# A change to a kernel

A Trainium2 kernel in raw Bass. Each change is traced through the code before it is run; then its result is given, and at the end why.

## The inputs

From the reference program:

~~~python
D_MODEL = 1024
BATCH = 1
SEQ = 1024
DEPTH = 1
D_MIX = D_MODEL
D_LRU = D_MIX // 2
LRU_BLOCKS = 8
LRU_BLOCK = D_LRU // LRU_BLOCKS
LRU_C = 8.0
CONV_W = 4
CONV_LEFT = 2
N_ATT_HEADS = 4
D_ATT = D_MIX - D_LRU
HEAD_DV = D_ATT // N_ATT_HEADS
HEAD_DK = HEAD_DV // 2
QK_W = N_ATT_HEADS * 2 * HEAD_DK
D_IN_PROJ = 2 * D_LRU + 2 * QK_W + D_ATT
SPLITS = [D_LRU, 2 * D_LRU, 2 * D_LRU + QK_W, 2 * D_LRU + 2 * QK_W]
N_BUCKETS = 32
MAX_DISTANCE = 128
Q_BLOCK = 128
N_EXPERTS = 16
EC_FACTOR = 2
D_FF_EXPERT = D_MODEL
EPS = 1e-6
D_PLE = 256
D_MIX_2 = 2 * D_MODEL
D_SSM = D_MIX_2 // 2
D_CONF = D_MIX_2 - D_SSM
SSM_HEAD_DIM = 64
SSM_HEADS = D_SSM // SSM_HEAD_DIM
SSM_GROUPS = 2
SSM_HPG = SSM_HEADS // SSM_GROUPS
SSM_STATE = 128
SSM_CONV_K = 4
CHUNK = 128
CONF_K = 31
LN_EPS = 1e-5
RMS_EPS = 1e-5
COLS = (D_SSM,
        D_SSM,
        SSM_GROUPS * SSM_STATE,
        SSM_GROUPS * SSM_STATE,
        SSM_HEADS,
        2 * D_CONF,
        D_CONF)
def setup_inputs(seed=0):
    out = dict(first_inputs(seed))
    for name, value in second_inputs(seed + 1).items():
        if name != "x":
            out[name + "_2"] = value
    return out
def setup_inputs(seed=0):
    import zlib
    import numpy as np
    out = dict(_drawn_inputs(seed))
    spreads = {}
    factors = {'lru_b_a': 2.707,
     'g_q': 8.0,
     'g_k': 8.0,
     'lambda_qk': 4.237,
     'g_attn_out': 6.791,
     'rel_bias': 4.001,
     'g_norm2': 3.363}
    for name, (base, spread) in spreads.items():
        noise = np.random.default_rng([zlib.crc32(name.encode()), seed]).standard_normal(out[name].shape)
        drawn = base * np.exp(spread * noise) if base else spread * noise
        out[name] = jnp.asarray(drawn.astype(out[name].dtype))
    for name, factor in factors.items():
        out[name] = (out[name] * factor).astype(out[name].dtype)
    return out
~~~

## The kernel

This version passes the check below. Parts that the changes do not touch are left out, as marked.

~~~python
import math
import numpy as np
import concourse.bass as bass
from concourse import mybir
from contextlib import ExitStack
F32 = mybir.dt.float32
F32R = mybir.dt.float32r
U32 = mybir.dt.uint32
ALU = mybir.AluOpType
ACT = mybir.ActivationFunctionType
AX = mybir.AxisListType
P = 128
D = 1024
S = 1024
KD = D // P
NT = S // P
HALF = 512
EPS = 1e-6
NLRU = 4
# ... lines 20 to 27 left out
SH = 16
HPG = 8
CONF_K = 31
COL_Z, COL_B, COL_DT, COL_GLU, COL_GATE = 1024, 2048, 2560, 2576, 4624
ALPHA = 2.0 ** 0.25
LN_EPS = 1e-5
NU = 3
# ... lines 35 to 40 left out
def program(nc, A, one_hot, out):
    def dram(name, shape):
        return nc.dram_tensor(name, shape, F32, kind="Internal").ap()
    bias_rows = dram("bias_rows", (HEADS, P * HALF))
    tokens_acc = dram("tokens_acc", (S, D))
    ffn_in = dram("ffn_in", (S, D))
    h_emb = dram("h_emb", (S, D))
    spill = dram("spill", (28, P, S))
    cs_rows = dram("cs_rows", (P, P))
    ple_rows = dram("ple_rows", (S, D))
    def cols(w, c0, n=HALF):
        return w[:, c0:c0 + n].rearrange("(k p) n -> p k n", p=P)
    w_mod, w_in, w_out = A["w_mod"][0], A["w_in"][0], A["w_out"][0]
    w_in2, w_out2, w_gate = A["w_in_2"][0], A["w_out_2"][0], A["w_ple_gate_2"][0]
# ... lines 55 to 61 stand in the diff
    units += [cols(w_out, HALF * u) for u in range(2)]
    U_GATE2 = len(units)
    units += [cols(w_mod, HALF * u) for u in range(10, 12)]
    U_MOE = len(units)
    def expert_units(e, names):
        return [A[w][0][e, HALF * kh:HALF * kh + HALF].rearrange("(k p) n -> p k n", p=P)
                for w in names for kh in range(2)]
    units += expert_units(0, ("w1", "w3"))
    for e in range(1, E):
        units += expert_units(e, ("w1", "w3")) + expert_units(e - 1, ("w2",))
    units += expert_units(E - 1, ("w2",))
    U_IN2 = len(units)
    IN2 = ("glu0", "glu1", "cg0", "glu2", "bc0", "glu3", "xs0", "xs1", "cg1", "z0", "z1")
# ... lines 75 to 81 stand in the diff
    U_PLE = len(units)
    units += [cols(w_gate, HALF * n) for n in range(2)]
    U_END = len(units)
    ctx = ExitStack()
    with ctx:
        def sb(name, shape, dt=F32):
            return ctx.enter_context(nc.sbuf_tensor(name, shape, dt))
        first_block_sems = []
        def sem(name, kept=False):
            s = nc.alloc_semaphore(name=name)
            if not kept:
                first_block_sems.append(s)
            return s
        W_BASE = -(-nc.sbuf_base // 64) * 64
        W = sb("W", [P, NU, KD * HALF])
        ring = [W[:, s, :].rearrange("p (k n) -> p k n", k=KD) for s in range(NU)]
        ring_low = nc.alloc_sbuf_tensor_at("ring_low", [P, NU, KD, HALF], F32R, offset=W_BASE)
# ... lines 99 to 146 left out
        VROWS = 42
# ... lines 148 to 156 left out
        MOE_SLOTS = 6
        w_ready = [sem(f"w_ready{s}", kept=True) for s in range(MOE_SLOTS)]
# ... lines 159 to 187 left out
        def send_units(sync, end):
            while sent[0] < min(end, U_END):
                u = sent[0]
                send_unit(sync, u)
                sent[0] += 1
        def send_unit(sync, u):
            s, was = home_of(u), [v for v in range(u) if home_of(v) == home_of(u)]
            if was:
                sync.wait_ge(*used_at[was[-1]])
# ... lines 197 to 205 stand in the diff
            return sum(32 if isinstance(units[v], tuple) else 16 for v in range(u + 1) if home_of(v) == home_of(u))
        def home_of(u):
            if U_MOE <= u < U_IN2:
                q = (u - U_MOE) % MOE_SLOTS
                return (U_MOE + q) % NU if q < NU else q
            if u < U_IN:
                return (0, 2)[u % 2]
            if u == U_GATE2 + 1:
                return (U_OUT + 1) % NU
            return (U_OUT2 + (u - U_OUT2) % 2) % NU if u >= U_OUT2 else u % NU
        def unit(pe, u):
            pe.wait_ge(w_ready[home_of(u)], unit_level(u))
            return ring[home_of(u)]
        def moe_slot(s):
            return W[:, s, :].rearrange("p (k n) -> p k n", k=4) if s < NU else tiles(26 + 4 * (s - NU), 4)
# ... lines 221 to 225 left out
        GROUPS = 4
# ... lines 227 to 244 left out
        group_ready = sem("group_ready")
# ... lines 246 to 254 left out
        def mod_product(pe, w, bank):
            for k in range(KD // GROUPS):
                for g in range(GROUPS):
                    kg = KD // GROUPS * g + k
                    ins = nc.tensor.matmul(Q[P // 4 * g:P // 4 * g + P // 4, bank, :], c_bc[:, kg], w[:, kg],
                                           start=k == 0, stop=k == KD // GROUPS - 1)
            ins.then_inc(mod_mm, 1)
        def small_loads(queue):
            def col(dst, v):
                queue.dma_start(dst, v, allow_slow_non_contiguous=True).then_inc(small_in, 16)
                n_small.append(1)
# ... lines 266 to 268 left out
            for d in range(2):
                for g, name in enumerate(("lru_b_a", "lru_b_x")):
# ... lines 271 to 290 left out
        h1_high, h1_low = rounded("h1_high", 16, [P, KD, S]), rounded("h1_low", 0, [P, KD, S])
        FEATURES = 16
        feature_home = [12, 13, 32, 15, 33] + [(12, 13, 32)[f % 3] for f in range(FEATURES - 5)]
        in_high = {t: rounded(f"in_high{t}", t, [P, KD, P]) for t in (12, 13, 15, 32, 33)}
        v_high = [rounded(f"v_high{t}", t, [P, 2, HALF]) for t in (14, 32, 12, 13)]
        U_V = U_IN + 4
        def feature_parts(f):
            s, c0 = (U_IN + f // 4) % NU, P * (f % 4)
            return ring[s][:, :, c0:c0 + P], in_high[feature_home[f]][:], ring_low[:, s, :, c0:c0 + P]
# ... lines 300 to 305 stand in the diff
        xc_ready = sem("xc_ready")
        gates_ready = sem("gates_ready")
        ratio_ready = sem("ratio_ready")
# ... lines 309 to 315 stand in the diff
        def feature_at(f):
            return f if f < 4 else 4 + 3 * (f - 4) if f < 4 + STEPS else 4 + 3 * STEPS + f - 4 - STEPS
        for i in range(4):
            used_at[U_IN + i] = (proj_mm, feature_at(4 * i + 3) + 1)
        used_at[U_V] = (proj_mm, 40)
        def pair_free(pe, n):
            if n >= 4:
                who = readers[n - 4]
                pe.wait_ge(proj_v if who == "v" else proj_s, readers[:n - 3].count(who))
        with nc.Block() as block:
            @block.sync
            def _(sync):
# ... lines 328 to 331 left out
                for u in (0, 1, U_IN, 2, 3, U_IN + 1, U_IN + 2):
                    send_unit(sync, u)
                sent[0] = U_IN + NU
                sync.wait_ge(h_scaled, KD)
                for d in range(2):
                    for g, name in enumerate(("lru_w_a", "lru_w_x")):
                        for half in range(2):
                            src = A[name][0, d].rearrange("(b two) c n -> two c b n", two=2)[half]
                            sync.dma_start(gate_w[DK * half:DK * half + DK, 2 * d + g], src).then_inc(gate_in, 16)
                send_units(sync, U_GATE1 + NU)
            @block.gpsimd
            def _(pool):
                g_link(nc.gpsimd.memset(ones[:], 1.0))
                g_link(nc.gpsimd.affine_select(out=ident[:], in_=ones[:], compare_op=ALU.is_equal, fill=0.0,
                                               base=0, pattern=[[-1, P]], channel_multiplier=1))
                g_link(nc.gpsimd.affine_select(out=tri[:], in_=ones[:], compare_op=ALU.is_ge, fill=0.0,
                                               base=0, pattern=[[1, P]], channel_multiplier=-1))
                nc.gpsimd.memset(eps_col, EPS).then_inc(consts, 1)
                nc.gpsimd.memset(eps5_col, LN_EPS).then_inc(consts, 1)
# ... lines 351 to 356 stand in the diff
            def _(pe):
                def turn_x(t):
                    pe.wait_ge(rows_ready, t + 1)
                    if t >= 2:
                        pe.wait_ge((tr_even, tr_odd)[t % 2], t // 2)
                    for k in range(KD):
                        ins = nc.tensor.transpose(Q[:, 2 * (t % 2) + k // 4, P * (k % 4):P * (k % 4) + P],
                                                  x_sb[:, t, P * k:P * k + P], ident[:])
                    ins.then_inc(tr_mm, 1)
                def turn_part(u):
                    pe.wait_ge(mod_copied, u + 1)
                    j0 = KD * (u % 2) + KD // 2 * (u // 2)
                    for j in range(j0, j0 + KD // 2):
                        ins = nc.tensor.matmul(Q[:, 7, 4 * KD + j:4 * KD + j + 1],
                                               mod_part[j // KD][:, P * (j % KD):P * (j % KD) + P], group_row[:, 0:1],
                                               start=True, stop=True)
                    ins.then_inc(cols_mm, 1)
                def three(bank, w_high, w_low, h_high, h_low, first, last):
                    nc.tensor.matmul(bank, w_high, h_high, start=first, stop=False)
                    nc.tensor.matmul(bank, w_low, h_high, start=False, stop=False)
# ... lines 377 to 383 stand in the diff
                        at = slice(HALF * half, HALF * half + HALF)
                        for k in range(KD):
                            ins = three(Q[:, 2 * (n % 4) + half, :], high[:, k], low[:, k],
                                        h1_high[:, k, at], h1_low[:, k, at], k == 0, k == KD - 1)
                    ins.then_inc(proj_mm, 1)
                def gates(j):
                    m, d = divmod(j, 2)
                    pe.wait_ge(xc_ready, m + 1)
# ... lines 392 to 397 left out
                                ins = nc.tensor.matmul(Q[rows, 2 * (n % 4) + half, :], gate_w[rows, 2 * d + g, m],
                                                       xc[rows, m, HALF * half:HALF * half + HALF],
                                                       start=True, stop=True)
                        ins.then_inc(proj_mm, 1)
                def first_of_all():
                    _, high, low = feature_parts(0)
                    parts = ((high, h1_high), (low, h1_high), (high, h1_low))
                    pe.wait_ge(in_high_ready, 1)
# ... lines 406 to 412 stand in the diff
                            nc.tensor.matmul(Q[:, half, :], w[:, 0], h[:, 0, HALF * half:HALF * half + HALF],
# ... lines 414 to 420 stand in the diff
                        ins = three(Q[:, 2 * f + half, :], high[:, k], low[:, k],
                                    h1_high[:, k, at], h1_low[:, k, at], k == 0, k == KD - 1)
                    if k == KD - 1:
                        ins.then_inc(proj_mm, 1)
                pe.wait_ge(consts, 2)
                pe.wait_ge(row_in, 48)
                nc.tensor.transpose(Q[:, 7, 0:4 * KD], row_stack, ident[0:4 * KD, 0:4 * KD]).then_inc(row_tr, 1)
                for t in range(6):
                    turn_x(t)
                pe.wait_ge(c_ready, 2)
# ... lines 431 to 440 stand in the diff
                first_of_all()
                early(1, 0)
                early(2, 0)
                mod_product(pe, unit(pe, 2), 6)
                pe.wait_ge(h1_low_ready, 2)
                for f in range(3):
                    early(f, 1)
                turn_part(2)
                mod_product(pe, unit(pe, 3), 6)
# ... lines 450 to 463 left out
                    feature(4 + j)
                    if j == 0:
                        pe.wait_ge(gate_in, 8 * 16)
                    gates(j)
                for f in range(4 + STEPS, FEATURES):
                    feature(f)
                for t in range(NT):
                    n = 32 + t
# ... lines 472 to 478 stand in the diff
                                    high[:, k % 2], low[:, k % 2], k == 0, k == KD - 1)
                    ins.then_inc(proj_mm, 1)
            @block.vector
            def _(dve):
                def copy_part(u):
                    dve.wait_ge(mod_mm, u + 1)
                    nc.vector.tensor_copy(mod_part[u % 2][:, HALF * (u // 2):HALF * (u // 2) + HALF],
                                          Q[:, (4, 5, 6, 6)[u], :]).then_inc(mod_copied, 1)
# ... lines 487 to 495 left out
                def scaled(k):
                    nc.vector.tensor_scalar(h_whole[:, k], hT[:, k], mod_cols[:, KD + k:KD + k + 1],
                                            mod_cols[:, k:k + 1], ALU.mult, ALU.add).then_inc(h_scaled, 1)
                def h_rest(k):
                    dve.wait_ge(h1_high_ready, k + 1)
                    nc.vector.tensor_tensor(h1_low[:, k], h_whole[:, k], h1_high[:, k].bitcast(F32), ALU.subtract)\
                        .then_inc(h1_low_ready, 1)
                def in_rest(f):
                    dve.wait_ge(in_high_ready, f + 1)
                    src, high, low = feature_parts(f) if f < FEATURES else v_parts(f - FEATURES)
                    nc.vector.tensor_tensor(low, src, high.bitcast(F32), ALU.subtract).then_inc(in_low_ready, 1)
# ... lines 507 to 522 left out
                def recurrence(j):
# ... lines 524 to 537 left out
                    lru_level.append(counts["v"])
# ... lines 539 to 544 left out
                    dve.wait_ge(rstd_ready, t + 1)
                    v_link(nc.vector.reciprocal(rstd[:, t:t + 1], rstd[:, t:t + 1]))
                    nc.vector.tensor_scalar_mul(x_sb[:, t], x_sb[:, t], rstd[:, t:t + 1]).then_inc(rows_ready, 1)
                    if t % 2:
                        dve.wait_ge(tr_mm, t)
                        nc.vector.tensor_copy(hT[:, :, P * (t - 1):P * t],
                                              bank2(0).rearrange("p (k n) -> p k n", k=KD)).then_inc(tr_even, 1)
                for u in range(2):
                    copy_part(u)
# ... lines 554 to 567 stand in the diff
                copy_part(3)
                in_rest(3)
                add_rows(1)
                for k in range(KD // 2, KD):
                    scaled(k)
                    if k > KD // 2:
                        h_rest(k - 1)
                h_rest(KD - 1)
                in_rest(4)
# ... lines 577 to 591 left out
                in_rest(5)
                in_rest(6)
                conv(1)
                copy_x(3)
                for j in range(STEPS):
# ... lines 597 to 599 left out
                    in_rest(7 + j)
                in_rest(FEATURES - 1)
                for p in range(KD // 2):
                    in_rest(FEATURES + p)
# ... lines 604 to 607 left out
            @block.scalar
            def _(act):
                def h_first(k):
                    act.wait_ge(h_scaled, k + 1)
                    nc.scalar.activation(h1_high[:, k], h_whole[:, k], ACT.Copy).then_inc(h1_high_ready, 1)
                def in_first(f):
                    if f < FEATURES:
                        u, (src, high, _) = U_IN + f // 4, feature_parts(f)
                        done = 0 if f < 5 else 3 if f < 8 else feature_at(f - 3) + 1
# ... lines 617 to 623 stand in the diff
                def evacuate(f):
                    n = feature_at(f)
                    act.wait_ge(proj_mm, n + 1)
                    if f < 8:
                        nc.scalar.activation(z_gelu[f - 4], bank2(n % 4), ACT.Gelu_apprx_tanh).then_inc(proj_s, 1)
                    else:
                        nc.scalar.activation(qk[:, f - 8], bank2(n % 4), ACT.Copy).then_inc(proj_s, 1)
                def gates(j):
                    m, d = divmod(j, 2)
                    if j:
                        act.wait_ge(v_done, lru_level[j - 1])
                    for g, dst in enumerate((t_r, t_i)):
# ... lines 636 to 638 left out
                        nc.scalar.activation(dst, bank2(n % 4), ACT.Sigmoid, bias=lru_b[:, b0:b0 + 1])\
                            .then_inc(proj_s, 1)
                    act.wait_ge(proj_s, 3 * j + 3)
                    c0 = NLRU * d + m
                    nc.scalar.activation(t_a, t_r, ACT.Exp, scale=c8[:, c0:c0 + 1])
                    nc.scalar.activation(t_t, t_r, ACT.Tanh, scale=c8n[:, c0:c0 + 1])
                    nc.scalar.activation(t_r, t_r, ACT.Exp, scale=c16[:, c0:c0 + 1]).then_inc(gates_ready, 1)
# ... lines 646 to 659 left out
                    nc.scalar.activation(tiles(24), x_sb[:, t], ACT.Square, accum_out=ssq[:, t:t + 1])\
                        .then_inc(ssq_ready, 1)
                    act.wait_ge(ssq_ready, t + 1)
                    nc.scalar.activation(rstd[:, t:t + 1], ssq[:, t:t + 1], ACT.Sqrt, bias=eps_col, scale=1.0 / D)\
                        .then_inc(rstd_ready, 1)
                    if t in (3, 5, 7):
                        read_turn(t - 2)
                read_turn(NT - 1)
# ... lines 668 to 675 stand in the diff
                    h_first(k)
                in_first(4)
                act.wait_ge(small_in, 16 * len(n_small))
                e_ = lam_tmp[:, 0:2 * NLRU]
                s_link(nc.scalar.activation(e_, lam_col, ACT.Abs))
                nc.scalar.activation(e_, e_, ACT.Exp, scale=-1.0).then_inc(lam_exp, 1)
                for f in (5, 6):
                    in_first(f)
# ... lines 684 to 690 left out
                in_first(FEATURES - 1)
                for f in range(5 + STEPS, FEATURES):
                    evacuate(f)
                    if f == 5 + STEPS:
                        in_first(FEATURES)
                    in_first(FEATURES + f - 4 - STEPS)
# ... lines 697 to 719 left out
        y_high = [rounded(f"ylru_high{m}", t, [P, S]) for m, t in enumerate((6, 7, 8, 9))]
        y_low = rounded("ylru_low", 34, [P, NLRU, S])
        ylru_high_ready, ylru_low_ready = sem("ylru_high_ready", kept=True), sem("ylru_low_ready", kept=True)
        def y_rest(dve, m):
            dve.wait_ge(ylru_high_ready, m + 1)
            nc.vector.tensor_tensor(y_low[:, m], y_lru[:, m], y_high[m][:].bitcast(F32), ALU.subtract)\
# ... lines 726 to 736 left out
        with nc.Block() as block:
# ... lines 738 to 748 left out
            def _(pool):
                def choose(a, base, pattern, per_row):
# ... lines 751 to 753 left out
                    made.append(1)
# ... lines 755 to 770 left out
            def _(pe):
# ... lines 772 to 781 left out
                def next_vector(i):
                    row_product(i)
                    if i < 5:
                        mod_product(pe, unit(pe, U_GATE1 + i + 1), 5)
# ... lines 786 to 808 left out
                mod_product(pe, unit(pe, U_GATE1), 5)
# ... lines 810 to 842 left out
            def _(act):
                def part(i):
# ... lines 845 to 877 left out
                part(0)
# ... lines 879 to 884 left out
                part(1)
# ... lines 886 to 892 left out
                part(2)
# ... lines 894 to 899 left out
                part(3)
                far(0)
                added(3)
                part(4)
                far(1)
                added(4)
                part(5)
# ... lines 907 to 910 left out
            def _(dve):
# ... lines 912 to 942 left out
                v_link(nc.vector.tensor_tensor(lam[:, 0:1], lam_pr[:, 2:3], lam_pr[:, 3:4], ALU.subtract))
# ... lines 944 to 977 left out
        SPARE = (U_OUT + 2) % NU
        W1_EARLY = rounded("out_high1", 10, [P, KD // 2, HALF])
        out_high_ready, out_low_ready = sem("out_high_ready"), sem("out_low_ready")
        def out_parts(n, k):
            s = (U_OUT + n) % NU
            high = ring_low[:, SPARE, k % 4 if n else k] if n == 0 or k >= KD // 2 else W1_EARLY[:, k]
            return ring[s][:, k], high, ring_low[:, s, k]
        def out_first(act, n, k):
            act.wait_ge(w_ready[(U_OUT + n) % NU], unit_level(U_OUT + n))
            src, high, _ = out_parts(n, k)
            nc.scalar.activation(high, src, ACT.Copy).then_inc(out_high_ready, 1)
        def out_rest(dve, n, k):
            dve.wait_ge(out_high_ready, KD * n + k + 1)
            src, high, low = out_parts(n, k)
            nc.vector.tensor_tensor(low, src, high.bitcast(F32), ALU.subtract).then_inc(out_low_ready, 1)
# ... lines 993 to 1132 left out
        PLE_SLOT = U_OUT % NU
# ... lines 1134 to 1156 left out
        with nc.Block() as block:
# ... lines 1158 to 1181 left out
            def _(pe):
                def three(n, t, k):
                    bank, at = Q[:, (NT * n + t) % 4, :], slice(P * t, P * t + P)
                    _, w_high, w_low = out_parts(n, k)
                    high, low = (y_high[k][:], y_low[:, k]) if k < NLRU else (att_high[:, k - NLRU], att_low[:, k - NLRU])
                    nc.tensor.matmul(bank, high[:, at], w_high, start=k == 0, stop=False)
                    nc.tensor.matmul(bank, high[:, at], w_low, start=False, stop=False)
                    return nc.tensor.matmul(bank, low[:, at], w_high, start=False, stop=k == KD - 1)
# ... lines 1190 to 1262 left out
                for i in range(2):
                    mod_product(pe, unit(pe, U_GATE2 + i), 0)
# ... lines 1265 to 1321 left out
            def _(pool):
                pool.dma_start(dt_w[:], w_in2[:, COL_DT:COL_DT + SH].rearrange("(k p) e -> p k e", p=P),
# ... lines 1324 to 1338 left out
            def _(dve):
# ... lines 1340 to 1354 left out
                def head_rest(h):
                    dve.wait_ge(att_high_ready, h + 1)
                    nc.vector.scalar_tensor_tensor(att_low[:, h], bank2(2 + h % 2), go_col,
                                                   att_high[:, h].bitcast(F32), ALU.mult, ALU.subtract)\
# ... lines 1359 to 1396 left out
                nc.vector.tensor_tensor(aff, raw, top.broadcast_to((P, 2, HT, E)), ALU.subtract).then_inc(shifted, 1)
# ... lines 1398 to 1414 left out
                v_link(nc.vector.tensor_tensor(best_f, top_f[0:E], late_f, ALU.subtract))
# ... lines 1416 to 1424 left out
        w_high = [rounded(f"w_high{j}", f, [P, 2, D]) for j, f in enumerate((8, 10, 14, 16))]
        w_low = [rounded(f"w_low{j}", f, [P, 2, D]) for j, f in enumerate((18, 20, 22, 24))]
# ... lines 1427 to 1436 left out
        def nth(r, j):
            return j if isinstance(r, int) and r == 0 else r * CPE + (j - (CPE - UP))
        def place_of(r, j):
            return j if isinstance(r, int) and r == 0 else j + UP
        def low_level(r, j):
            return low_v, nth(r, j) + 1
        def weights_in(r, j):
            q = place_of(r, j) // 2
            level = unit_level(U_MOE + q)
            level = level if isinstance(r, int) and r == 0 else r * 16 + (level - 16)
            return w_ready[home_of(U_MOE + q)], level
# ... lines 1448 to 1488 left out
        w2_high = [rounded(f"w2_high{j}", f, [P, KD, P]) for j, f in enumerate((32, 7))]
        folded = tiles(2)[:, 0:S // GROUPS]
# ... lines 1491 to 1500 left out
        for name in IN2:
            kind, m = name[:-1], int(name[-1])
            if kind == "glu":
# ... lines 1504 to 1506 left out
        at_z5 = order.index(("z", 5))
        order[at_z5:at_z5] = [("mean", 0), ("mean", 1)]
        at_z6 = order.index(("z", 6))
        order[at_z6:at_z6] = [("var", 0), ("var", 1)]
        order.insert(order.index(("gate", 1)), ("dt", 0))
        order.insert(order.index(("gate", 3)), ("turn", 0))
        place = {what: n for n, what in enumerate(order)}
# ... lines 1514 to 1516 left out
        for i in range(len(chunks) + 4):
            if 0 <= i - 2 < len(chunks) and chunks[i - 2][0] in ("bc", "xs"):
                act_list.append(("first", chunks[i - 2]))
            if i < len(chunks):
                act_list.append(("high", i))
            for p in (i - 3, i - 2):
                if 0 <= p < len(chunks) and (chunks[p][0] in ("bc", "xs")) == (p == i - 3) and chunks[p][0] != "value":
                    act_list.append(("step", chunks[p]))
        at_z7 = act_list.index(("high", chunks.index(("z", 7))))
# ... lines 1526 to 1528 left out
        v_level = {w: i + 1 for i, w in enumerate(vector_reads)}
        s_level = {w: i + 1 for i, w in enumerate(scalar_steps)}
# ... lines 1531 to 1536 left out
        DT_AT = chunks.index(("dt", 0))
# ... lines 1538 to 1540 left out
        FOLD = S // GROUPS
        conf_scaled, conf_act = sem("conf_scaled"), sem("conf_act")
        cg_in, cg_used = [sem(f"cg_in{j}") for j in range(4)], sem("cg_used")
        for i, name in enumerate(IN2):
            kind, m = name[:-1], int(name[-1])
            last = ("value", 2 * m + 1) if kind == "glu" else (kind, 4 * m + 3)
            used_at[U_IN2 + i] = (in2_mm, place[last] + 1)
        def split_of2(i):
            if chunks[i][0] == "dt":
                return dt_w[:], w2_high[i % 2][:, :, 0:SH], w2_high[i % 2][:, :, SH:2 * SH]
            u, c0 = chunk_of(chunks[i])
            return ring[u % NU][:, :, c0:c0 + P], w2_high[i % 2][:], ring_low[:, u % NU, :, c0:c0 + P]
        def short_dst(what):
            return bc_conv[:, what[1]] if what[0] == "bc" else stage[staged.index(what) % 2]
        def chunk_of(what):
            kind, m = what
            if kind in ("gate", "value"):
                return U_IN2 + IN2.index(f"glu{m // 2}"), P * (m % 2) + (256 if kind == "gate" else 0)
            return U_IN2 + IN2.index(f"{kind}{m // 4}"), P * (m % 4)
# ... lines 1560 to 1566 left out
        spare, spare2 = (W[:, (U_OUT2 + j) % NU, :].rearrange("p (j n) -> p j n", j=4) for j in (2, 1))
        decayed = [spare2[:, 0], tiles(2), spare[:, 0]]
        conf_sq = [tiles(0), tiles(1), tiles(3), tiles(5), tiles(37)] + [spare2[:, j] for j in (0, 2, 3)]
        W2_Z6 = (32, 7)[chunks.index(("z", 6)) % 2]
# ... lines 1571 to 1602 left out
        def product2(pe, n, i, k, halves):
            if chunks[i][0] == "dt":
                high, low, rows = w2_high[i % 2][:, :, 0:SH], w2_high[i % 2][:, :, SH:2 * SH], slice(0, SH)
            else:
                u, c0 = chunk_of(chunks[i])
                high, low, rows = w2_high[i % 2][:], ring_low[:, u % NU, :, c0:c0 + P], slice(0, P)
            for w, x in ((high, hT_high), (high, hT_low), (low, hT_high)):
                for half in halves:
                    ins = nc.tensor.matmul(Q[rows, 2 * pair_of(n) + half, :], w[:, k],
                                           x[:, k, HALF * half:HALF * half + HALF],
                                           start=k == 0 and w is high and x is hT_high,
                                           stop=k == KD - 1 and w is low)
            return ins
        def high_part2(act, i):
            src, high, _ = split_of2(i)
            if chunks[i][0] != "dt":
                u = chunk_of(chunks[i])[0]
                act.wait_ge(w_ready[u % NU], unit_level(u))
            if i >= 2:
                act.wait_ge(in2_mm, place[chunks[i - 2]] + 1)
            nc.scalar.activation(high, src, ACT.Copy).then_inc(split_high, 1)
        def low_part2(dve, i):
            src, high, low = split_of2(i)
            dve.wait_ge(split_high, i + 1)
            nc.vector.tensor_tensor(low, src, high.bitcast(F32), ALU.subtract).then_inc(split_low, 1)
        with nc.Block() as block:
            @block.sync
            def _(sync):
                for u in range(MOE_SLOTS, UPE * E):
# ... lines 1632 to 1636 left out
                    sync.dma_start(moe_slot(s), units[U_MOE + u]).then_inc(w_ready[s], 16)
# ... lines 1638 to 1640 left out
                send_units(sync, U_IN2 + NU - 1)
# ... lines 1642 to 1650 left out
                send_units(sync, U_IN2 + NU)
# ... lines 1652 to 1656 left out
            def _(pe):
# ... lines 1658 to 1667 left out
                def product(r, j, bank, high, low):
                    pe.wait_ge(*low_level(r, j))
                    wh, wl = split_of(r, j)
                    for k in range(2):
                        kx = 2 * (j % 4) + k
                        for x, w in ((high, wh), (high, wl), (low, wh)):
                            for n in range(2):
                                ins = nc.tensor.matmul(Q[:, bank + n, :], x[:, kx], w[:, k, HALF * n:HALF * n + HALF],
                                                       start=kx == 0 and x is high and w is wh,
                                                       stop=kx == KD - 1 and x is low)
# ... lines 1678 to 1717 left out
                def turn_vecs():
                    pe.wait_ge(small2_in, 16 * (4 + NT + 8))
                    for m in range(12):
                        bank, c0 = 5 + 2 * (m // 6), VROWS * (m % 6)
                        ins = nc.tensor.transpose(Q[:, bank, c0:c0 + VROWS], stack[:, P * m:P * m + P],
# ... lines 1723 to 1755 left out
            def _(act):
# ... lines 1757 to 1760 left out
                def rounded_turn(dst):
                    return nc.scalar.activation(dst[:], bank2(3).rearrange("p (k n) -> p k n", k=KD), ACT.Copy)
                def high(r, j):
                    if j % 2 == 0:
                        act.wait_ge(*weights_in(r, j))
                    if not (isinstance(r, int) and r == 0 and j < NB_C):
# ... lines 1767 to 1829 left out
            def _(dve):
                def low_part(t):
                    dve.wait_ge(emb_T, t + 1)
                    cols_t = slice(P * t, P * t + P)
                    nc.vector.tensor_tensor(hT_low[:, :, cols_t], bank2(t % 2).rearrange("p (k n) -> p k n", k=KD),
                                            hT_high[:, :, cols_t].bitcast(F32), ALU.subtract).then_inc(emb_T_low, 1)
# ... lines 1836 to 1845 left out
                def low(r, j):
                    wh, wl = split_of(r, j)
                    dve.wait_ge(high_ready, nth(r, j) + 1)
                    nc.vector.tensor_tensor(wl[:], chunk_src(r, j), wh[:].bitcast(F32), ALU.subtract).then_inc(low_v, 1)
                def low_turn(dst, high):
                    return nc.vector.tensor_tensor(dst[:], bank2(3).rearrange("p (k n) -> p k n", k=KD),
                                                   high[:].bitcast(F32), ALU.subtract)
# ... lines 1853 to 1867 left out
                def outputs(e, first=False, pair=2):
                    gate = gval[:, e:e + 1] if isinstance(e, int) else gval[:, bass.ds(e, 1)]
                    dve.wait_ge(moe_mm, CPE * E if isinstance(e, int) and e == E - 1 else nth(e + 1, CPE - 1) + 1)
# ... lines 1871 to 1874 left out
                def round_(r, second=False, third=False, last=False):
                    for j in (4, 5):
                        low(r, j)
                    if not second:
                        outputs(r - 2, first=third)
                    low(r, 6)
                    turned_h(r - 1)
                    for j in (7, 8, 9, 10, 11):
                        low(r, j)
                    if not last:
                        turned_x(r + 1)
                    low(r + 1, 0)
                    hidden(r)
                    for j in (1, 2) if last else (1, 2, 3):
                        low(r + 1, j)
                for j in (0, 1):
                    low(0, j)
                turned_x(0)
                for j in (2, 3, 4, 5, 6, 7):
                    low(0, j)
                for j in range(2):
                    low(1, j)
                hidden(0, first=True)
                turned_x(1)
                for j in (2, 3):
                    low(1, j)
# ... lines 1901 to 1907 left out
                low(E, 3)
# ... lines 1909 to 1944 left out
            def _(pool):
# ... lines 1946 to 1951 left out
                def scatter(e):
# ... lines 1953 to 1955 left out
                    if isinstance(e, int) and e == E - 1:
# ... lines 1957 to 1979 left out
                for i, (r0, v) in enumerate(rows):
# ... lines 1981 to 1986 left out
        with nc.Block() as block:
# ... lines 1988 to 2035 left out
            def _(pe):
                def spread(n):
                    for g in range(GROUPS):
                        c0 = FOLD * (g % 2)
                        ins = nc.tensor.matmul(Q[:, 2 * pair_of(n) + g // 2, c0:c0 + FOLD],
# ... lines 2041 to 2098 left out
                for n, (kind, m) in enumerate(order):
# ... lines 2100 to 2105 left out
                    if kind == "turn":
                        pe.wait_ge(scan_ready, 1)
                        for j, src in enumerate((dt_f, cs_f, w_f)):
                            ins = nc.tensor.transpose(Q[:, 2 * pair_of(n), P * j:P * j + P], src, ident[:])
                        ins.then_inc(in2_mm, 1)
                        continue
                    if kind in ("mean", "var") and m == 0:
                        for k in range(KD):
                            src, ready = (conf[:, k], conf_ready) if kind == "mean" else (conf_sq[k], sq_ready2)
                            pe.wait_ge(ready, k + 1)
                            for g in range(GROUPS):
                                ins = nc.tensor.matmul(Q[32 * g:32 * g + 32, 2 * pair_of(n), 0:FOLD], ones[:, 0:32],
                                                       src[:, FOLD * g:FOLD * g + FOLD], start=k == 0, stop=k == KD - 1)
# ... lines 2119 to 2126 left out
                    i = chunks.index((kind, m))
# ... lines 2128 to 2143 left out
            def _(act):
# ... lines 2145 to 2186 left out
                for todo, what in act_list:
# ... lines 2188 to 2200 left out
                    if todo == "first":
                        src, dst, col = pair(what), short_dst(what), m if kind == "xs" else KD + m
                        if kind == "xs":
                            i = staged.index(what)
                            act.wait_ge(stage_out[i % 2], 16 * (i // 2))
                        nc.scalar.activation(dst, src, ACT.Identity, bias=vecs[:, col, 36:37], scale=vecs[:, col, 35:36])\
# ... lines 2207 to 2213 left out
                    if kind == "gate":
                        src = pair(what)
                        if m:
                            act.wait_ge(in2_v, v_level["value", m - 1])
                        ins = nc.scalar.activation(sig, src, ACT.Sigmoid, bias=vecs[:, m, 41:42])
                    elif kind in ("cg", "z"):
                        src = pair(what)
                        i = staged.index(what)
                        if i >= 2:
                            act.wait_ge(stage_out[i % 2], 16 * (i // 2))
                        ins = nc.scalar.activation(stage[i % 2], src, ACT.Silu)
                    elif kind == "bc":
                        act.wait_ge(in2_v, v_level[what])
                        ins = nc.scalar.activation(bc_conv[:, m], bc_conv[:, m], ACT.Silu)
                    elif kind == "xs":
                        act.wait_ge(in2_v, v_level[what])
                        i = staged.index(what)
                        ins = nc.scalar.activation(stage[i % 2], stage[i % 2], ACT.Silu)
                    elif kind in ("mean", "var") and m == 0:
                        func, bias, scale = (ACT.Copy, 0.0, 1.0) if kind == "mean" else (ACT.Sqrt, eps5_col, 1.0 / D)
                        ins = nc.scalar.activation(folded, pair(what)[:, 0:FOLD], func, bias=bias, scale=scale)
                    elif kind == "dt":
# ... lines 2236 to 2259 left out
            def _(dve):
# ... lines 2261 to 2279 left out
                def short_conv(what):
                    n, i = place[what], shorts.index(what)
# ... lines 2282 to 2284 left out
                    raw, dst = bank2(pair_of(n)), short_dst(what)
                    for j in range(1, 4):
                        ins = nc.vector.scalar_tensor_tensor(dst[:, j:], raw[:, 0:S - j], vecs[:, col, 35 - j:36 - j],
                                                             dst[:, j:], ALU.mult, ALU.add)
# ... lines 2289 to 2300 left out
                def inputs(i):
# ... lines 2302 to 2309 left out
                    for j, part in enumerate((0, 2)):
                        dst = x_dt[i % 3][:, HALF * j:HALF * j + HALF].rearrange("p (h n) -> p h n", h=HPG)
                        per_head = segment_cols(part, i).rearrange("p (h o) -> p h o", o=1)
                        ins = nc.vector.tensor_tensor(dst, xg, per_head.broadcast_to((P, HPG, DK)), ALU.mult)
# ... lines 2314 to 2323 left out
                def conf_low_part(t):
                    dve.wait_ge(conf_high_ready, t + 1)
                    nc.vector.tensor_tensor(conf_low[:, :, P * t:P * t + P], conf[:, :, P * t:P * t + P],
                                            conf_high[:, :, P * t:P * t + P].bitcast(F32), ALU.subtract)\
# ... lines 2328 to 2368 left out
                for p, what in enumerate(chunks):
# ... lines 2370 to 2375 left out
                    elif kind in ("bc", "xs"):
# ... lines 2377 to 2403 left out
                low_part2(dve, chunks.index(("z", 6)))
                low_part2(dve, chunks.index(("z", 7)))
# ... lines 2406 to 2444 left out
        unit_high = [rounded("unit_high", 34, [P, KD, HALF])[:], ring_low[:, (U_OUT2 + 2) % NU]]
# ... lines 2446 to 2469 left out
        out2_level = [NT, LEAVE] + [LEAVE + 2 * y_order.index((s, NT - 1)) + 2 for s in (2, 3)]
# ... lines 2471 to 2474 left out
        for n in range(2):
            used_at[U_PLE + n] = (gate_mm, g_order.index((n, NT - 1)) + 1)
# ... lines 2477 to 2481 left out
        with nc.Block() as block:
            @block.sync
            def _(sync):
# ... lines 2485 to 2488 left out
                for dst, v in ((b_out, A["b_out_2"][0]), (ln1_g, A["ln1_g_2"][0])):
                    sync.dma_start(dst, bc_row(v, D)).then_inc(rows_in, 16)
# ... lines 2491 to 2504 left out
                for dst, v in ((ln2_g, A["ln2_g_2"][0]), (ln2_b, A["ln2_b_2"][0])):
                    sync.dma_start(dst, bc_row(v, D)).then_inc(tail_in, 16)
                send_units(sync, U_END)
                sync.wait_ge(ple_read, g_order.index((0, 3)) + 1)
# ... lines 2509 to 2514 left out
            def _(pool):
                for s in range(1, 6):
                    slot = home_of(U_OUT2 + s)
                    for k in range(KD):
                        src, low, high = ring[slot][:, k], ring_low[:, slot, k], unit_high[s % 2][:, k].bitcast(F32)
                        pool.wait_ge(unit_high_ready, KD * s + k + 1)
                        nc.gpsimd.tensor_tensor(low, src, high, ALU.subtract).then_inc(unit_low_ready, 1)
            @block.tensor
            def _(pe):
                def product(s, t, bank, high, low, first=0, end=KD):
                    w_high, w_low = unit_high[s % 2], ring_low[:, home_of(U_OUT2 + s)]
                    for k in range(first, end):
                        if t == 0:
                            pe.wait_ge(*((unit_low_ready, KD * (s - 1) + k + 1) if s else (first_low_ready, k + 1)))
                        for x, w in ((high, w_high), (high, w_low), (low, w_high)):
                            ins = nc.tensor.matmul(Q[:, bank, :], x[:, k, tile_cols(t)], w[:, k],
                                                   start=k == first and x is high and w is w_high,
                                                   stop=k == end - 1 and x is low)
# ... lines 2533 to 2558 left out
                for i, (s, t) in enumerate(y_order):
# ... lines 2560 to 2567 left out
                for i, (n, t) in enumerate(g_order):
# ... lines 2569 to 2578 left out
            def _(act):
                def unit_high_part(s):
                    u = U_OUT2 + s
                    slot = home_of(u)
                    act.wait_ge(w_ready[slot], unit_level(u))
# ... lines 2584 to 2624 left out
                for i, (n, t) in enumerate(g_order):
# ... lines 2626 to 2632 left out
            def _(dve):
                def normed(t, g, b, var, root, ready):
# ... lines 2635 to 2639 left out
                    v_link(nc.vector.scalar_tensor_tensor(res[:, t], res[:, t], mv[:, 0:1], g, ALU.subtract, ALU.mult))
# ... lines 2641 to 2643 left out
                def first_low(k):
                    dve.wait_ge(unit_high_ready, k + 1)
                    slot = home_of(U_OUT2)
                    nc.vector.tensor_tensor(ring_low[:, slot, k], ring[slot][:, k], unit_high[0][:, k].bitcast(F32),
                                            ALU.subtract).then_inc(first_low_ready, 1)
                def conf_low_part(t):
                    nc.vector.tensor_tensor(conf_low[:, :, tile_cols(t)], conf[:, :, tile_cols(t)],
                                            conf_high[:, :, tile_cols(t)].bitcast(F32), ALU.subtract)\
# ... lines 2652 to 2662 left out
                def y_low_part(t):
                    dve.wait_ge(y_high_ready, t + 1)
                    nc.vector.tensor_tensor(y_low[:, :, tile_cols(t)], y_ssm[:, :, tile_cols(t)],
                                            y_high[:, :, tile_cols(t)].bitcast(F32), ALU.subtract).then_inc(y_low_ready, 1)
                def h1_low_part(t):
                    dve.wait_ge(h1T_high_ready, t + 1)
                    nc.vector.tensor_tensor(h1T_low[:, :, tile_cols(t)],
                                            bank2(t % 2).rearrange("p (k n) -> p k n", k=KD),
                                            h1T_high[:, :, tile_cols(t)].bitcast(F32), ALU.subtract)\
# ... lines 2672 to 2708 left out
                for i, (s, t) in enumerate(y_order):
# ... lines 2710 to 2727 left out
                for i, (n, t) in enumerate(g_order):
# ... lines 2729 to 2738 left out
                    if n == 1:
# ... lines 2740 to 2745 left out
                        v_link(nc.vector.scalar_tensor_tensor(res[:, t], res[:, t], mv[:, 0:1], ln2_g,
                                                              ALU.subtract, ALU.mult))
                        nc.vector.scalar_tensor_tensor(res[:, t], res[:, t], rstd[:, t:t + 1], ln2_b,
                                                       ALU.mult, ALU.add).then_inc(out_ready, 1)
NAMES = ['x', 'c', 'w_mod', 'b_mod', 'g_norm1', 'w_in', 'conv_w', 'conv_b', 'lru_w_a', 'lru_b_a', 'lru_w_x',
# ... lines 2751 to 2771 left out
~~~

## The check

Each version is built for the chip and then run in the instruction-level simulator with its race detector on. The run must end, and the outputs must be finite and agree with the reference within bounds. A version can fail by a data race, a semaphore race, a deadlock, NaN or inf, wrong values, a read of memory that it has not written, or a refusal by the build. The simulator fills memory that was never written with NaN and refuses most reads of bytes that still belong to an earlier tile.

## Change 1, to the kernel above

~~~diff
--- before.py
+++ after.py
@@ -55,7 +55,8 @@
     U_SHIFT1 = 0
     units = [cols(w_mod, HALF * u) for u in (0, 2, 1, 3)]
     U_IN = len(units)
-    units += [cols(w_in, HALF * u) for u in range(5)]
+    units += [(cols(w_in, 0, HALF // 2), cols(w_in, HALF // 2, HALF // 2))]
+    units += [cols(w_in, HALF * u) for u in range(1, 5)]
     U_GATE1 = len(units)
     units += [cols(w_mod, HALF * u) for u in range(4, 10)]
     U_OUT = len(units)
@@ -75,7 +76,7 @@
     start = {"cg": COL_GATE, "bc": COL_B, "xs": 0, "z": COL_Z}
     for name in IN2:
         kind, m = name[:-1], int(name[-1])
-        units.append((COL_GLU + 256 * m, COL_GLU + 1024 + 256 * m) if kind == "glu"
+        units.append(tuple(cols(w_in2, COL_GLU + 1024 * j + 256 * m, 256) for j in range(2)) if kind == "glu"
                      else cols(w_in2, start[kind] + HALF * m))
     U_OUT2 = len(units)
     units += [cols(w_out2[D * k:D * k + D], HALF * n) for k in (1, 0) for n in range(2)]
@@ -197,9 +198,8 @@
             src = units[u]
             dst = moe_slot(s) if U_MOE <= u < U_IN2 else ring[s]
             if isinstance(src, tuple):
-                for half, c0 in enumerate(src):
-                    sync.dma_start(dst[:, :, 256 * half:256 * half + 256], cols(w_in2, c0, 256))\
-                        .then_inc(w_ready[s], 16)
+                for half, part in enumerate(src):
+                    sync.dma_start(dst[:, :, 256 * half:256 * half + 256], part).then_inc(w_ready[s], 16)
             else:
                 sync.dma_start(dst, src).then_inc(w_ready[s], 16)
         def unit_level(u):
@@ -300,6 +300,12 @@
         def v_parts(p):
             s = U_V % NU
             return ring[s][:, 2 * p:2 * p + 2], v_high[p][:], ring_low[:, s, 2 * p:2 * p + 2]
+        POOL_LOW = (0, 2)
+        def wait_low(pe, f):
+            if f in POOL_LOW:
+                pe.wait_ge(in_low_pool, POOL_LOW.index(f) + 1)
+            else:
+                pe.wait_ge(in_low_ready, f + 1 - sum(g < f for g in POOL_LOW))
         proj_mm = sem("proj_mm")
         proj_v, proj_s = sem("proj_v"), sem("proj_s")
         gate_in = sem("gate_in")
@@ -309,7 +315,7 @@
         root_ready = sem("root_ready")
         lam_exp = sem("lam_exp")
         h_scaled, h1_high_ready, h1_low_ready = sem("h_scaled"), sem("h1_high_ready"), sem("h1_low_ready")
-        in_high_ready, in_low_ready = sem("in_high_ready"), sem("in_low_ready")
+        in_high_ready, in_low_ready, in_low_pool = sem("in_high_ready"), sem("in_low_ready"), sem("in_low_pool")
         lru_level = []
         STEPS = 8
         readers = "v" * 4 + "sss" * STEPS + "s" * 4 + "v" * 8
@@ -351,6 +357,10 @@
                 g_link(nc.gpsimd.memset(group_row, 0.0))
                 for g in range(GROUPS):
                     nc.gpsimd.memset(group_row[P // 4 * g:P // 4 * g + 1, :], 1.0).then_inc(group_ready, 1)
+                for f in POOL_LOW:
+                    pool.wait_ge(in_high_ready, f + 1)
+                    src, high, low = feature_parts(f)
+                    nc.gpsimd.tensor_tensor(low, src, high.bitcast(F32), ALU.subtract).then_inc(in_low_pool, 1)
                 pool.wait_ge(h_scaled, KD)
                 small_loads(pool)
             @block.tensor
@@ -377,7 +387,7 @@
                     return nc.tensor.matmul(bank, w_high, h_low, start=False, stop=last)
                 def feature(f):
                     n = feature_at(f)
-                    pe.wait_ge(in_low_ready, f + 1)
+                    wait_low(pe, f)
                     pair_free(pe, n)
                     _, high, low = feature_parts(f)
                     for half in range(2):
@@ -406,7 +416,7 @@
                     pe.wait_ge(h1_high_ready, 1)
                     for p, (w, h) in enumerate(parts):
                         if p == 1:
-                            pe.wait_ge(in_low_ready, 1)
+                            wait_low(pe, 0)
                         if p == 2:
                             pe.wait_ge(h1_low_ready, 1)
                         for half in range(2):
@@ -414,7 +424,7 @@
                                              start=p == 0, stop=False)
                 def early(f, k):
                     if k == 0:
-                        pe.wait_ge(in_low_ready, f + 1)
+                        wait_low(pe, f)
                     _, high, low = feature_parts(f)
                     for half in range(2):
                         at = slice(HALF * half, HALF * half + HALF)
@@ -431,10 +441,10 @@
                 mod_product(pe, unit(pe, 0), 4)
                 for t in range(6, NT):
                     turn_x(t)
+                mod_product(pe, unit(pe, 1), 5)
                 pe.wait_ge(group_ready, GROUPS)
                 pe.wait_ge(row_kept, 1)
                 turn_part(0)
-                mod_product(pe, unit(pe, 1), 5)
                 turn_part(1)
                 pe.wait_ge(tr_even, NT // 2)
                 pe.wait_ge(tr_odd, NT // 2)
@@ -472,7 +482,7 @@
                     pair_free(pe, n)
                     for k in range(KD):
                         if t == 0 and k % 2 == 0:
-                            pe.wait_ge(in_low_ready, FEATURES + k // 2 + 1)
+                            wait_low(pe, FEATURES + k // 2)
                         _, high, low = v_parts(k // 2)
                         at = slice(P * t, P * t + P)
                         ins = three(Q[:, 2 * (n % 4), :], h1_high[:, k, at], h1_low[:, k, at],
@@ -554,14 +564,12 @@
                 add_rows(0)
                 dve.wait_ge(tr_odd, NT // 2)
                 scaled(0)
-                in_rest(0)
+                scaled(1)
                 h_rest(0)
                 in_rest(1)
-                scaled(1)
-                in_rest(2)
-                h_rest(1)
                 scaled(2)
                 scaled(3)
+                h_rest(1)
                 h_rest(2)
                 copy_part(2)
                 h_rest(3)
@@ -617,7 +625,7 @@
                     else:
                         u, (src, high, _) = U_V, v_parts(f - FEATURES)
                         done = feature_at(FEATURES - 5) + 3 if f == FEATURES else feature_at(f - 4) + 1
-                    act.wait_ge(w_ready[u % NU], unit_level(u))
+                    act.wait_ge(w_ready[u % NU], unit_level(u) - (16 if f < 2 else 0))
                     if done:
                         act.wait_ge(proj_mm, done)
                     nc.scalar.activation(high, src, ACT.Copy).then_inc(in_high_ready, 1)
@@ -668,8 +676,9 @@
                 in_first(0)
                 in_first(1)
                 h_first(0)
+                h_first(1)
                 in_first(2)
-                for k in range(1, KD // 2):
+                for k in range(2, KD // 2):
                     h_first(k)
                 in_first(3)
                 for k in range(KD // 2, KD):
~~~

### Trace

1. Hunks in order.
- `units` for the first w_in unit becomes a pair of 256-column patterns; glu units become pairs of patterns.
- `send_unit` sends each part into `dst[:, :, 256*half:...]`, each adding 16 to `w_ready[s]`.
- `POOL_LOW = (0, 2)` and `wait_low` are new, with a new semaphore `in_low_pool`.
- GpSimd gets two subtractions before its `h_scaled` wait.
- The PE waits in `feature`, `first_of_all`, `early` and the v loop go through `wait_low`.
- `mod_product(pe, unit(pe, 1), 5)` moves above `turn_part(0)`.
- VectorE loses `in_rest(0)` and `in_rest(2)`; `scaled(1)` moves up and `h_rest(1)` moves down.
- `in_first` waits for `unit_level(u) - 16` when f < 2.
- ScalarE does `h_first(1)` before `in_first(2)`.

2. Patterns. `cols(w_in, 0, 256)` and `cols(w_in, 256, 256)` give [128, 8, 256] each, matching the ring slices of [128, 8, 256]. For glu m=3, part 0 starts at COL_GLU+768 and part 1 at COL_GLU+1792, the same starts as before. Shapes and values hold.

3. Levels. U_IN = 4. `home_of(0..3)` is 0, 2, 0, 2 and `home_of(4)` is 4 % 3 = 1, so unit 4 is the first in slot 1. `unit_level(4)` is 32. The next slot-1 unit is 7, with level 48. Every later wait built from `unit_level` picks up the extra 16, since the function counts 32 per tuple. In `weights_in` the offset is `r * 16 + (level - 16)`, which also carries it. No printed constant bypasses this.

4. Low-part counters. VectorE now issues `in_rest` for 1, 3, 4, 5 and on. `wait_low` gives f=1: 2-1 = 1; f=3: 4-2 = 2; f=4: 3; f=15: 14; f=16 (first v part): 15; f=19: 18. VectorE increments once each for 1, 3..19, which is 18 in total. GpSimd gives 1 for f=0 and 2 for f=2. The counts match. `in_rest(f)` still waits on `in_high_ready` at f+1, and ScalarE still issues the high parts in ascending order.

5. Is the new GpSimd operand legal, and are its bytes ready? Source `ring[1][:, :, 0:128]`, high in tile 12, low in `ring_low[:, 1, :, 0:128]` are all SBUF, so the no-PSUM rule is not touched. For f=2 the columns are 256:384 with high in tile 32. `pool.wait_ge(in_high_ready, f + 1)` orders both behind ScalarE, which has read the same ring bytes by then. The in-place output has the same pattern as its source, as VectorE had it. Tile 12 is rewritten by `in_first(5)`, whose `done` is 3: proj_mm reaches 3 after the early features, and PE reached those through `wait_low(pe, 0)` and `wait_low(pe, 2)`. The reuse is ordered.

6. Can the new orders lock? VectorE: scaled(0), scaled(1), h_rest(0) (needs h1_high 1), in_rest(1) (needs in_high 2), scaled(2), scaled(3), h_rest(1), h_rest(2), copy_part(2). ScalarE: in_first(0), in_first(1), h_first(0), h_first(1) (needs h_scaled 2, already issued), in_first(2), h_first(2), h_first(3). GpSimd: f=0 after in_high 1, f=2 after in_high 3. PE: first_of_all needs h1_low 1, early(1,0) needs in_low_ready 1, early(2,0) needs in_low_pool 2, then mod_product of unit 2 frees copy_part(2). No cycle appears. GpSimd's later `h_scaled >= 8` needs copy_part(3), which needs mod_mm 4; PE reaches that without the small loads in the printed lines.

7. Early features at k=1. PE waits `h1_low_ready >= 2`; h_rest(1) itself waited for h1_high 2, so both h1 parts of k=1 are present.

8. The moved mod_product. It writes bank 5, while turn_x uses banks 0 to 3, mod_product 0 uses bank 4 and turn_part uses bank 7. Its first matmul has `start=True`. mod_mm still rises for u=0 and then u=1, so copy_part(0) on bank 4 and copy_part(1) on bank 5 wait for the right products. The moved product waits only for unit 1's DMA. Sync sends 0, 1, U_IN before anything that depends on used_at[0]. This closes cleanly.

9. The weakened wait. Sync issues unit 4 as two DMAs in a row with nothing between them:
`sync.dma_start(dst[:, :, 256 * half:256 * half + 256], part).then_inc(w_ready[s], 16)`.
Both target w_ready[1], from 0 to 32. ScalarE for f=0 and f=1 executes `act.wait_ge(w_ready[u % NU], unit_level(u) - (16 if f < 2 else 0))`, that is w_ready[1] >= 16. It then reads columns 0:128 and 128:256, both written by the first DMA.
Does 16 mean that the first DMA has landed? "DMA: Bandwidth & Descriptors" in the Trainium skill says that a completion count is made of separate +1 writes from up to 16 engines, that completion is not FIFO per issuing engine, and that with two DMAs in flight on one semaphore a lower threshold can be filled by the later DMA's early increments. Here 10 increments from the first half and 6 from the second satisfy 16 while six engines' partitions of columns 0:256 are still unwritten.
Does anything else order it? The preceding ScalarE work concerns x rows, and sync has no wait between the two halves. No printed line closes it.

10. Compared with the full waits: f=2 waits for 32, glu units wait for their full level, and `small_in`, `gate_in` and `row_in` are awaited at totals in the printed lines. Only f=0 and f=1 wait partway through a pair in flight. The same race also leaves the ScalarE read of ring[1] unordered with the first DMA's write, but its root is the threshold that either DMA's increments can meet.

11. Weighing: counters, operand rules, banks and queue order hold. The one fault is the wait at 16 on w_ready[1] with 32 outstanding. A detector that does not assume DMA order within a queue should report it at the first `in_first(0)`, most naturally as a semaphore race, with a data race as the second name. The remaining doubt is whether the detector treats DMAs of one queue as completing in order, which would let the version pass.

Verdict before the run: it fails with a semaphore race (chance of passing: 17 in 100).

### Result

The version failed with a semaphore race.

~~~text
SemaphoreRace: Activation (I-1761) waits for semaphore $101 w_ready1 >= 16, which can be met by SP (I-70) (incremented it to 16) and also by SP (I-71) (incremented it to 32): on hardware the wait may pass after either.
~~~

## Trying a fix

Step 9 found this: Activation (I-1761) is likely `in_first(0)`, and SP (I-70) and SP (I-71) the two halves of unit `U_IN` on `w_ready1`. A wait between the halves orders the second's increments after the 16 counted and adds no semaphore. Glu waits take full levels.

~~~diff
--- before.py
+++ after.py
@@ -200,4 +200,6 @@
             if isinstance(src, tuple):
                 for half, part in enumerate(src):
+                    if u == U_IN and half:
+                        sync.wait_ge(w_ready[s], unit_level(u) - 16)
                     sync.dma_start(dst[:, :, 256 * half:256 * half + 256], part).then_inc(w_ready[s], 16)
             else:
~~~

SP issues the second half only after `w_ready[1]` has reached 16, so only the first half can meet the waits of f = 0 and f = 1. The first half depends on nothing later, so no lock arises, and all levels stay as they are. Units 2 and 3 are issued later. What remains is a second fault behind this one, in the work moved to GpSimd or in the new order, where some lines are left out. Chance of passing: 88 in 100.

The patched version failed with a data race.

~~~text
RaceCondition: Serialization hazard (Pool instruction with Q7 core 0 writing SBUF partitions 32-47 then Pool instruction with Q7 core 2 writing SBUF partitions 32-47): the earlier instruction is Pool instruction #13 and engine Pool is only synchronized with Pool instructions through #11 when the current instruction issues; two Q7 cores both reading, or both writing, the same 16 SBUF partitions at the same time can corrupt data and hang the Pool engine (seen on trn2 hardware). Make the Pool engine wait for the earlier instruction's completion before it issues the current one.
Earlier instruction:
I-113 :  PL Memset out=[dt.float32@keep_set+12288:[[384, 1], [1, 128]]] mode=Const constant=1065353216  update:S[group_ready]++1
Current instruction:
[cut]
~~~

### A second try, on top of the first

The semaphore race is gone, so its cause was right; a second fault that it hid now shows. Pool instruction #13 is I-113, a memset of 1.0 at offset 12288 with row step 384, which is partition 32: the `group_row` write for g = 1. It starts at partition 32, so Q7 core 0 serves 32-47. The current instruction's text is cut; the only Pool compute printed next in this block is the change's `nc.gpsimd.tensor_tensor` for f = 0, which starts at partition 0, so core 2 serves 32-47. Its one wait, on `in_high_ready`, says nothing of Pool's `group_row` memsets, and Pool is synchronized only through #11. The writes for g = 2 and 3 carry the same hazard. Pool must wait for all `GROUPS` increments of `group_ready` before the loop. The two subtractions share start partition 0 and need no wait between them.

~~~diff
--- before.py
+++ after.py
@@ -360,4 +360,5 @@
                 for g in range(GROUPS):
                     nc.gpsimd.memset(group_row[P // 4 * g:P // 4 * g + 1, :], 1.0).then_inc(group_ready, 1)
+                pool.wait_ge(group_ready, GROUPS)
                 for f in POOL_LOW:
                     pool.wait_ge(in_high_ready, f + 1)
~~~

Each of the four one-row memsets adds 1 to `group_ready`, and the PE already waits for `GROUPS`, so 4 is the full count and is met by earlier Pool work alone: no lock. The wait covers every `group_row` write before the first subtraction. The remaining risk is a third fault in the reordered first block, such as reuse of tile 12 or 32 or of a slot in a left-out line. Chance of passing: 86 in 100.

The patched version passed the check.

The pass confirms that both faults are gone and that the first two had no third behind them that this check finds; it was not run on a chip. The patches cure them. The wait on SP orders more than needed: it gives up the overlap of the two halves and also holds back units 2, 3, `U_IN + 1` and `U_IN + 2`, which SP sends after them.

## Why change 1 failed

A threshold on a semaphore names a DMA only if nothing issued before the wait passes can fill the same count; an increment that the wait does not count is safe once it is ordered after the wait or after those counted. The trace takes from the Trainium skill's DMA page that a later DMA's increments can fill a lower count. The second rule is that two Pool compute instructions whose start partitions put different Q7 cores on the same 16 partitions, both reading or both writing them, need a completion wait or an explicit drain between them.

Before the change one DMA filled the slot and every feature waited for its full count, and VectorE, not GpSimd, did the subtractions for features 0 and 2.

A chip would be harmed by either: ScalarE could read columns 0:128 or 128:256 before some partitions have landed, and two cores writing the same partitions can corrupt data or hang the Pool engine (neither was run on one).

The trace in hindsight. Step 9 decided the first failure, and its 10 + 6 example recounts correctly. The levels in step 3 and the counters in step 4 hold as well.

Step 5 looked at GpSimd's operands and at their order behind ScalarE, but not at Pool's own memsets that come just before at other start partitions. So "The one fault" in step 11 is false: the run after the first repair showed a second one.

Step 10 put `row_in` among totals "in the printed lines", but only the wait at 48 is printed, not the loads that raise it; that part rested on left-out lines.

The result settles the doubt in step 11 for this wait: the detector does not take the increments of these two DMAs of one queue as landing in order.

To carry over. When one load is split into several DMAs so that a consumer can start on the first part, check whether they share a semaphore: a wait below the total of the increments in flight does not show which DMA has landed. When compute moves to GpSimd, compare its start partition with those of the Pool instructions still unfinished before it.
